# A change to a kernel

A Trainium2 kernel in raw Bass. Each change is traced through the code before it is run; then its result is given, and at the end why.

## The inputs

From the reference program:

~~~python
D_MODEL = 1024
BATCH = 1
SEQ = 128
DEPTH = 1
DEC_BATCH = 1
DEC_SEQ = 256
PAST_LEN = 128
GRID_W = 64
NA_HEADS = 8
NA_HEAD_DIM = 64
NA_WIDTH = NA_HEADS * NA_HEAD_DIM
WIN_H_MAX = 8
WIN_W = 16
COL_BLOCK = 16
COL_SPAN = COL_BLOCK + WIN_W
CTX_Q_BLOCK = 128
FNET_GROUPS = 4
FNET_GROUP_DIM = 64
FNET_WIDTH = FNET_GROUPS * FNET_GROUP_DIM
CONV_WIDTH = 256
CONV_KERNEL = 31
N_BRANCH = 3
IN_COLS = 3 * NA_WIDTH + FNET_WIDTH + 2 * CONV_WIDTH + N_BRANCH * D_MODEL
N_MOD = 6
MOE_GROUPS = 4
EXPERTS_PER_GROUP = 8
N_EXPERTS = MOE_GROUPS * EXPERTS_PER_GROUP
EXPERT_TOPK = 2
EXPERT_HIDDEN = 256
EPS = 1e-6
NEG_INF = -1e30
kernel_name = 'hybrid_na_fnet_conv_hmoe_diffusion_step'
_drawn_inputs = setup_inputs
def setup_inputs(seed: int = 0) -> dict:
    key = jax.random.key(seed)
    ks = iter(jax.random.split(key, 40))
    def nrm(shape, scale):
        return jax.random.normal(next(ks), shape, jnp.float32) * scale
    d = D_MODEL
    return {
        'x_prompt': nrm((BATCH, SEQ, d), 1.0),
        'x_sample': nrm((DEC_BATCH, DEC_SEQ, d), 1.0),
        'cache_k': nrm((DEC_BATCH, DEPTH, NA_HEADS, PAST_LEN, NA_HEAD_DIM), 1.0),
        'cache_v': nrm((DEC_BATCH, DEPTH, NA_HEADS, PAST_LEN, NA_HEAD_DIM), 1.0),
        'c': nrm((DEC_BATCH, d), 1.0),
        'c_ctx': nrm((d,), 1.0),
        'w_mod': nrm((DEPTH, d, N_MOD * d), 0.5 * d ** -0.5),
        'b_mod': nrm((DEPTH, N_MOD * d), 0.02),
        'norm1_g': 1.0 + nrm((DEPTH, d), 0.05),
        'w_in': nrm((DEPTH, d, IN_COLS), d ** -0.5),
        'rpb': nrm((DEPTH, NA_HEADS, 2 * WIN_H_MAX - 1, 2 * WIN_W - 1), 0.1),
        'w_attn_o': nrm((DEPTH, NA_WIDTH, d), NA_WIDTH ** -0.5),
        'w_fnet': nrm((DEPTH, FNET_WIDTH, d), FNET_WIDTH ** -0.5),
        'conv_dw': nrm((DEPTH, CONV_KERNEL, CONV_WIDTH), CONV_KERNEL ** -0.5),
        'conv_b': nrm((DEPTH, CONV_WIDTH), 0.02),
        'conv_ln_g': 1.0 + nrm((DEPTH, CONV_WIDTH), 0.05),
        'conv_ln_b': nrm((DEPTH, CONV_WIDTH), 0.02),
        'w_conv_o': nrm((DEPTH, CONV_WIDTH, d), CONV_WIDTH ** -0.5),
        'w_out': nrm((DEPTH, d, d), d ** -0.5),
        'norm2_g': 1.0 + nrm((DEPTH, d), 0.05),
        'w_group': nrm((DEPTH, d, MOE_GROUPS), d ** -0.5),
        'b_group': nrm((DEPTH, MOE_GROUPS), 0.01),
        'w_router': nrm((DEPTH, d, N_EXPERTS), d ** -0.5),
        'b_router': nrm((DEPTH, N_EXPERTS), 0.01),
        'w1': nrm((DEPTH, N_EXPERTS, d, EXPERT_HIDDEN), d ** -0.5),
        'w3': nrm((DEPTH, N_EXPERTS, d, EXPERT_HIDDEN), d ** -0.5),
        'w2': nrm((DEPTH, N_EXPERTS, EXPERT_HIDDEN, d), EXPERT_HIDDEN ** -0.5),
        'final_g': 1.0 + nrm((d,), 0.05),
    }
def setup_inputs(seed=0):
    import zlib
    import numpy as np
    out = dict(_drawn_inputs(seed))
    spreads = {}
    factors = {'cache_k': 3.934,
     'cache_v': 3.151,
     'rpb': 64.0,
     'conv_b': 8.0,
     'conv_ln_g': 6.199,
     'conv_ln_b': 8.0,
     'norm2_g': 2.68,
     'b_group': 8.0,
     'b_router': 8.0}
    for name, (base, spread) in spreads.items():
        noise = np.random.default_rng([zlib.crc32(name.encode()), seed]).standard_normal(out[name].shape)
        drawn = base * np.exp(spread * noise) if base else spread * noise
        out[name] = __import__('jax').numpy.asarray(drawn.astype(out[name].dtype))
    for name, factor in factors.items():
        out[name] = (out[name] * factor).astype(out[name].dtype)
    return out
~~~

## The kernel

This version passes the check below. Parts that the changes do not touch are left out, as marked.

~~~python
from contextlib import ExitStack
import concourse.bass as bass
from concourse import mybir
F32 = mybir.dt.float32
F32R = mybir.dt.float32r
I32 = mybir.dt.int32
ALU = mybir.AluOpType
ACT = mybir.ActivationFunctionType
AX = mybir.AxisListType.X
P = 128
D = 1024
KT = D // P
NCTX, NLAT = 128, 256
N = NCTX + NLAT
# ... lines 15 to 17 left out
PAIRS = HEADS // 2
GRID_W, GRID_H = 64, 4
NDR = 6
RPB_R, RPB_C = 15, 31
FW, FG = 256, 64
CW, CK = 256, 31
PAD = CK // 2
ZW = PAD + NCTX + PAD + NLAT + PAD
CO = ZW - 2 * PAD
LAT0 = NCTX + PAD
COL_Q, COL_K, COL_V = 0, 512, 1024
COL_F = 1536
COL_C = COL_F + FW
COL_G = COL_C + 2 * CW
GROUPS, EPG, EH = 4, 8, 256
NE = GROUPS * EPG
ROUNDS = (N + P - 1) // P
EPS = 1e-6
NEG = -1e30
RING = 6
SLOT = 2048
CH = SLOT // 2
SPLIT = 4
V_CTX, V_C, V_N1, V_N2, V_BM, V_CB, V_LG, V_LB = 0, 8, 16, 24, 32, 80, 82, 84
V_ROWS = 86
SMALL = ("c_ctx", "c", "norm1_g", "norm2_g", "b_mod", "conv_b", "conv_ln_g", "conv_ln_b")
MOD_FIRST = (0, 4, 1, 5, 2, 6, 3, 7)
MOD_LATER = range(8, 24)
MOD_ORDER = list(MOD_FIRST) + list(MOD_LATER)
SLOTS = [("mod", j) for j in MOD_FIRST]
SLOTS += [("uf", 0), ("uc", 0), ("mod", 8), ("uc", 1), ("mod", 9), ("mod", 10)]
for _i, _s in enumerate((("q", 0), ("k", 0), ("q", 1), ("k", 1), ("v", 0), ("v", 1))):
# ... lines 50 to 56 stand in the diff
SLOTS += [("wo", j) for j in range(4)]
PRE = len(SLOTS)
CHUNKS = []
# ... lines 60 to 66 stand in the diff
    CHUNKS += [("wo", _j, 0), ("wo", _j, 1)]
PRE_CH = len(CHUNKS)
BY_COLUMNS = ("q", "k", "uc", "wo")
SHORT = ("fc", "at")
ITEM = [("A", 0), ("B", 0)]
for _e in range(1, EPG):
    ITEM += [("A", _e), ("B", _e), ("C", _e - 1)]
ITEM += [("C", EPG - 1)]
ITEM_CH = 2 * len(ITEM)
assert len(ITEM) % RING == 0 and ITEM_CH % SPLIT == 0
# ... lines 77 to 83 stand in the diff
    return CHUNKS.index((kind, j, 0))
def chunk_at(kind, j, part):
    return CHUNKS.index((kind, j, part))
def slot_of(i):
    return SLOTS.index(CHUNKS[i][:2])
# ... lines 89 to 95 stand in the diff
    by = POOL_PRE[i]
    return by, sum(b == by for b in POOL_PRE[:i + 1])
def cut_count_item(i):
    if i < 0:
        return cut_count(PRE_CH + i)
    by = POOL_ITEM[i]
    return by, sum(b == by for b in POOL_PRE) + sum(b == by for b in POOL_ITEM[:i + 1])
def parts(kind, j):
    return [("chunk", chunk_at(kind, j, 0)), ("chunk", chunk_at(kind, j, 1))]
WINDOW = parts("uf", 0)
_uc, _later = parts("uc", 0) + parts("uc", 1), []
WINDOW += [_uc[0], ("fpos", 0), _uc[1], ("mod", 8), ("ffeat", 0), ("fpos", 1), _uc[2], ("mod", 9), ("ffeat", 1), _uc[3],
           ("mod", 10), ("glu", 0)]
for _k, _j in (("q", 0), ("k", 0), ("q", 1), ("k", 1), ("v", 0), ("v", 1)):
    _later += parts(_k, _j)
for _i, _c in enumerate(_later):
# ... lines 112 to 134 stand in the diff
          y_prompt, y_sample, new_k, new_v):
    ctx = ExitStack()
    with ctx:
        base = (nc.sbuf_base + 31) // 32 * 32
        top = nc.sbuf_usable_end
        class Region:
            def __init__(self, start, size=None):
                self.start, self.at, self.end = start, start, start + size if size else top
            def tile(self, name, shape, dt=F32):
                size = 4
                for s in shape[1:]:
                    size *= s
                t = nc.alloc_sbuf_tensor_at(name, shape, dt, offset=self.at)
                self.at += (size + 31) // 32 * 32
                assert self.at <= self.end, (name, self.at, self.end)
                return t
        R = Region(base)
        raw = R.tile("raw", [P, RING, SLOT])
        w_hi = R.tile("w_hi", [P, SPLIT, CH], F32R)
        w_lo = R.tile("w_lo", [P, SPLIT, CH], F32R)
        xT = R.tile("xT", [P, KT, N])
        ident = R.tile("ident", [P, P])
        ones = R.tile("ones", [P, P])
        tri = R.tile("tri", [P, P])
        iota_s = R.tile("iota_s", [P, P])
        vec_t = R.tile("vec_t", [P, V_ROWS])
        taps = R.tile("taps", [P, 2, CK])
        cond = R.tile("cond", [P, 2, KT])
        cond_t = R.tile("cond_t", [P, 2, KT])
# ... lines 164 to 180 left out
        h_hi = Rh.tile("h_hi", [P, KT, N], F32R)
        h_lo = Rh.tile("h_lo", [P, KT, N], F32R)
# ... lines 183 to 186 left out
        fn_hi = Rb.tile("fn_hi", [P, 2, N], F32R)
        fn_lo = Rb.tile("fn_lo", [P, 2, N], F32R)
        cv_hi = Rb.tile("cv_hi", [P, 2, N], F32R)
        cv_lo = Rb.tile("cv_lo", [P, 2, N], F32R)
# ... lines 191 to 193 left out
        kT = Rx.tile("kT", [P, PAIRS, N])
# ... lines 195 to 263 left out
        fin = Rm.tile("fin", [P, 8])
        out_tiles = [out_t[:, 0, :], out_t[:, 1, :], hg32[:]]
        ps = ctx.enter_context(nc.psum_tensor("ps", [P, 8, 512], F32))
        def sem(name):
            return ctx.enter_context(nc.semaphore(name))
        raw_ready = [sem(f"raw_ready{i}") for i in range(RING)]
        hi_ready, chunk_done = sem("hi_ready"), sem("chunk_done")
        lo_ready, lo_ready_pool = sem("lo_ready"), sem("lo_ready_pool")
        rows_in, taps_in, x_in, ck_in, cv_in, dft_in, bias_in, gr_in, fg_in = (
            sem(n) for n in ("rows_in", "taps_in", "x_in", "ck_in", "cv_in", "dft_in", "bias_in", "gr_in", "fg_in"))
        ident_step, consts_ready, mask_step = (
            sem(n) for n in ("ident_step", "consts_ready", "mask_step"))
        vec_turned, vec_ready, cond_tanh, cond_ready = (
            sem(n) for n in ("vec_turned", "vec_ready", "cond_tanh", "cond_ready"))
        x_turned, x_ready, sq_ready, ssq_step, std_ready, xn_ready, xn_turned, xn_out = (
            sem(n) for n in ("x_turned", "x_ready", "sq_ready", "ssq_step", "std_ready", "xn_ready", "xn_turned",
                             "xn_out"))
        mod_done, modrow_ready, mod_turned, mod_read = (
            sem(n) for n in ("mod_done", "modrow_ready", "mod_turned", "mod_read"))
        h32_ready, h_hi_ready, h_ready = sem("h32_ready"), sem("h_hi_ready"), sem("h_ready")
        q_ready, k_ready, ck_turned, ck_ready, kctx_turned, kout_ready, store_k, store_v, u_ready, v_ready = (
            sem(n) for n in ("q_ready", "k_ready", "ck_turned", "ck_ready", "kctx_turned", "kout_ready", "store_k",
                             "store_v", "u_ready", "v_ready"))
        fnet_pos, z_ready, fnet_feat, fn_hi_ready, fn_ready = (
            sem(n) for n in ("fnet_pos", "z_ready", "fnet_feat", "fn_hi_ready", "fn_ready"))
        glu_tanh, zpad_zero, z_conv, conv_step, ln_mean, ln_centred, ln_sq, ln_var, ln_std, ln_out, ln_tanh = (
            sem(n) for n in ("glu_tanh", "zpad_zero", "z_conv", "conv_step", "ln_mean", "ln_centred", "ln_sq",
                             "ln_var", "ln_std", "ln_out", "ln_tanh"))
        silu_ready, cv_hi_ready, cv_ready = sem("silu_ready"), sem("cv_hi_ready"), sem("cv_ready")
# ... lines 293 to 300 stand in the diff
                             "grp_shift", "grp_exp", "exp_gap", "exp2"))
        group_hot, ranks, routed = sem("group_hot"), sem("ranks"), sem("routed")
        sel_ready, gathered, hg_out, hg_turned, hg_hi_ready, hg_ready, sel_turned, selT_ready, cmb_ready = (
            sem(n) for n in ("sel_ready", "gathered", "hg_out", "hg_turned", "hg_hi_ready", "hg_ready",
                             "sel_turned", "selT_ready", "cmb_ready"))
        x_std = sem("x_std")
        h2_ready_pool = sem("h2_ready_pool")
        h2_scaled, comb_ready, weighted = sem("h2_scaled"), sem("comb_ready"), sem("weighted")
        silu_e, x2_ready, y_zero, y_last, y_hi_last, y_lo_last, combined_last = (
            sem(n) for n in ("silu_e", "x2_ready", "y_zero", "y_last", "y_hi_last", "y_lo_last", "combined_last"))
        e_tanh, hid_ready, hid_turned, hd_hi_ready, hd_ready, y_hi_ready, y_ready, combined, added = (
            sem(n) for n in ("e_tanh", "hid_ready", "hid_turned", "hd_hi_ready", "hd_ready", "y_hi_ready",
                             "y_ready", "combined", "added"))
        out_turned, out_std, out_ready = sem("out_turned"), sem("out_std"), sem("out_ready")
        store_y = [sem(f"store_y{t}") for t in range(NT)]
        act_step, dve_step = sem("act_step"), sem("dve_step")
        w_mod_v = w_mod[0].rearrange("(k p) c -> p k c", p=P)
        w_in_v = w_in[0].rearrange("(k p) c -> p k c", p=P)
        w_out_v = w_out[0].rearrange("(k p) c -> p k c", p=P)
        w_at_v = w_attn_o[0].rearrange("(k p) c -> p k c", p=P)
        w_fn_v = w_fnet[0].rearrange("(k p) c -> p k c", p=P)
        w_cv_v = w_conv_o[0].rearrange("(k p) c -> p k c", p=P)
        w1_v = w1[0].rearrange("e (k p) f -> e p k f", p=P)
        w3_v = w3[0].rearrange("e (k p) f -> e p k f", p=P)
        w2_v = w2[0].rearrange("e (k p) d -> e p k d", p=P)
        def slot_loads(kind, j, r):
            full = raw[:, r, :].rearrange("p (k c) -> p k c", k=KT)
            halves = raw[:, r, :].rearrange("p (h k c) -> p h k c", h=2, k=KT)
            if kind == "mod":
                return [(full, w_mod_v[:, :, 256 * j:256 * j + 256])]
            if kind in ("q", "k", "v", "uf"):
                c0 = {"q": COL_Q, "k": COL_K, "v": COL_V, "uf": COL_F}[kind] + 256 * j
                return [(full, w_in_v[:, :, c0:c0 + 256])]
            if kind == "uc":
# ... lines 335 to 339 left out
            if kind == "fc":
# ... lines 341 to 345 left out
            if kind == "g12":
# ... lines 347 to 355 left out
        N_LOADS = {"mod": 1, "q": 1, "k": 1, "v": 1, "uf": 1, "uc": 2, "fc": 2, "at": 1, "g0": 2, "g12": 2, "wo": 1, "A": 2, "B": 2, "C": 1}
        seen = [0] * RING
        pre_count = []
        for s, (kind, j) in enumerate(SLOTS):
# ... lines 360 to 363 left out
        for s, (kind, e) in enumerate(ITEM):
# ... lines 365 to 388 left out
        def act_split(act, i):
            (kind, _, part), s = CHUNKS[i], slot_of(i)
            if part == 0:
                act.wait_ge(raw_ready[s % RING], pre_count[s])
            if i >= SPLIT:
                act.wait_ge(chunk_done, i - SPLIT + 1)
            act.activation(cut_chunk(w_hi, kind, i % SPLIT), raw_chunk(kind, s % RING, part), ACT.Copy).then_inc(hi_ready, 1)
# ... lines 396 to 398 left out
        def low_split(eng, i):
            (kind, _, part), s = CHUNKS[i], slot_of(i)
            eng.wait_ge(hi_ready, i + 1)
            eng.tensor_tensor(cut_chunk(w_lo, kind, i % SPLIT), raw_chunk(kind, s % RING, part),
                              cut_chunk(w_hi, kind, i % SPLIT).bitcast(F32), ALU.subtract)\
                .then_inc(lo_ready_pool if POOL_PRE[i] else lo_ready, 1)
        def act_split_item(act, it, i):
            r, b = (PRE + i // 2) % RING, (PRE_CH + i) % SPLIT
            if i % 2 == 0:
                act.wait_ge(raw_ready[r], it * per_item[r] + item_count[i // 2])
            act.wait_ge(chunk_done, it * ITEM_CH + (PRE_CH + i - SPLIT + 1))
            act.activation(w_hi[:, b, :], raw[:, r, CH * (i % 2):CH * (i % 2) + CH], ACT.Copy).then_inc(hi_ready, 1)
# ... lines 411 to 413 left out
        def low_split_item(eng, it, i):
            r, b = (PRE + i // 2) % RING, (PRE_CH + i) % SPLIT
            eng.wait_ge(hi_ready, it * ITEM_CH + (PRE_CH + i + 1))
# ... lines 417 to 422 left out
        for s, (kind, e) in enumerate(ITEM):
            (down_chunks if kind == "C" else up_chunks).setdefault(e, []).extend([2 * s, 2 * s + 1])
        for s, (kind, e) in enumerate(ITEM):
# ... lines 426 to 438 left out
        def _(sp):
# ... lines 440 to 443 left out
            for s, (kind, j) in enumerate(SLOTS):
# ... lines 445 to 452 left out
                if s >= RING:
                    before, of = SLOTS[s - RING]
                    if before == "mod":
                        sp.wait_ge(mod_done, MOD_ORDER.index(of) + 1)
                    else:
                        for by_pool in (False, True):
                            mine = [i for i, c in enumerate(CHUNKS) if c[:2] == (before, of) and POOL_PRE[i] == by_pool]
# ... lines 460 to 463 left out
            def item(it, g):
                for s, (kind, e) in enumerate(ITEM):
                    last = 2 * (s - RING) + 1
                    if POOL_ITEM[last] or POOL_ITEM[last - 1]:
                        sp.wait_ge(chunk_done, it * ITEM_CH + (PRE_CH + last + 1))
# ... lines 469 to 483 left out
        def _(pool):
# ... lines 485 to 496 left out
            for i in range(first_chunk("v")):
                if POOL_PRE[i]:
# ... lines 499 to 511 left out
            for i in range(first_chunk("v"), PRE_CH):
                if POOL_PRE[i]:
# ... lines 514 to 520 left out
            pool.wait_ge(mg_ready, KT)
# ... lines 522 to 532 left out
        def _(act):
# ... lines 534 to 540 left out
            def split_to(n):
                nonlocal split_at
                while split_at < min(n, PRE_CH):
                    act_split(act, split_at)
                    split_at += 1
# ... lines 546 to 554 left out
            def mod_row(n):
# ... lines 556 to 558 left out
                act.activation(modrow[:, n % 2, :], mod_out(n), ACT.Copy).then_inc(modrow_ready, 1)
            def high_h(p):
                for k in (2 * p, 2 * p + 1):
                    act.wait_ge(h32_ready, k + 1)
                    act.activation(h_hi[:, k, :], h32[:, k, :], ACT.Copy).then_inc(h_hi_ready, 1)
# ... lines 564 to 570 left out
            for k in range(KT):
                act.wait_ge(x_turned, k + 1)
                act.activation(xT[:, k, :], ps[:, 6 + k % 2, 0:N], ACT.Copy).then_inc(x_ready, 1)
# ... lines 574 to 599 left out
            def ln_act(stage):
# ... lines 601 to 603 left out
                elif stage == 3:
                    act.wait_ge(ln_var, 1)
                    act.activation(crs[:], ps[:, 5, 0:CO], ACT.Sqrt, bias=eps_t[:, 0:1], scale=1.0 / CW).then_inc(ln_std, 1)
                elif stage == 6:
                    act.wait_ge(ln_out, 1)
                    act.activation(csq[:], acc[:], ACT.Tanh, scale=0.5).then_inc(ln_tanh, 1)
                elif stage == 7:
                    act.wait_ge(silu_ready, 1)
                    for at, o in ((0, 0), (LAT0, NCTX)):
                        w = NCTX if o == 0 else NLAT
                        act.activation(cv_hi[:, :, o:o + w], acc[:, :, at:at + w], ACT.Copy, scale=0.5)\
                            .then_inc(cv_hi_ready, 1)
            def turned_copy(u):
                h, part = u // 3, u % 3
                act.wait_ge(turned, u + 1)
                if h >= 1:
                    act.wait_ge(pv_done, h)
                if part == 0:
                    act.activation(ptc[:], ps[:, 5 + u % 2, 0:P], ACT.Copy).then_inc(turned_out, 1)
                else:
                    act.activation(ptl[:, :, part - 1, :], ps[:, 5 + u % 2, 0:3 * P].rearrange("p (a q) -> p a q", a=3),
                                   ACT.Copy).then_inc(turned_out, 1)
            for what, n in WINDOW:
                if what == "chunk":
                    kind, j, part = CHUNKS[n]
                    split_to(n + 4)
                    if kind == "q":
                        act.wait_ge(chunk_done, n + 1)
                        if n == first_chunk("q"):
# ... lines 633 to 638 stand in the diff
                    ln_act(n)
                elif what == "ckt":
                    act.wait_ge(ck_turned, 1)
                    act.activation(ckT[:].rearrange("p a n -> p (a n)"), ps[:, 5, :], ACT.Copy).then_inc(ck_ready, 1)
                elif what == "kout":
                    act.wait_ge(kout_ready, 1)
                    act.dma_start(new_k[0, 0].rearrange("h n d -> n h d"), k_out[:].rearrange("p (h d) -> p h d", h=HEADS))\
                        .then_inc(store_k, 16)
                elif what == "modend":
                    act.wait_ge(v_ready, 2)
                    act.dma_start(new_v[0, 0].rearrange("h n d -> n h d"),
                                  v_tok[:, 0, :].rearrange("p (h d) -> p h d", h=HEADS)).then_inc(store_v, 16)
                elif what == "glu":
                    act.wait_ge(chunk_done, first_chunk("uc", n) + 2)
                    act.wait_ge(zpad_zero, 1)
                    act.activation(csq[:, n, 0:N], ps[:, 4 + 2 * n, 0:N], ACT.Tanh, scale=0.5).then_inc(glu_tanh, 1)
                elif what == "fpos":
                    act.wait_ge(fnet_pos, 2 * n + 1)
                    if n == 1:
                        act.wait_ge(fnet_feat, 1)
                    act.activation(z_cs[:, :, 0:NCTX], ps[:, 0, 0:2 * NCTX].rearrange("p (a n) -> p a n", a=2), ACT.Copy)
                    act.wait_ge(fnet_pos, 2 * n + 2)
                    act.activation(z_cs[:, :, NCTX:N], ps[:, 1, 0:2 * NLAT].rearrange("p (a n) -> p a n", a=2), ACT.Copy)\
                        .then_inc(z_ready, 1)
                elif what == "ffeat":
                    act.wait_ge(fnet_feat, n + 1)
                    act.activation(fn_hi[:, n, :], ps[:, 2, 0:N], ACT.Copy).then_inc(fn_hi_ready, 1)
                elif what == "unit" and n < UNITS:
                    exp_unit(n)
                elif what == "turn" and 0 <= n:
                    if n < UNITS:
                        turned_copy(n)
                    if n and n % 6 == 0:
# ... lines 672 to 683 stand in the diff
                elif what == "g2":
                    i = chunk_at("g12", n, 1)
                    split_to(i + 4)
                    act.wait_ge(chunk_done, i + 1)
                    if n >= 1:
                        act.wait_ge(mg2_done, n)
                    act.activation(th[:, 1, :], ps[:, 0, 0:N], ACT.Tanh, scale=0.5).then_inc(gate_tanh, 1)
            act.wait_ge(store_v, 16)
            for d in range(KT):
                i = chunk_at("g0", d // 2, d % 2)
                split_to(i + 4)
                act.wait_ge(chunk_done, i + 1)
                if d == 0:
                    act.wait_ge(mg2_done, KT)
                if d >= 2:
                    act.wait_ge(merged, d - 1)
                act.activation(th[:, d % 2, :], ps[:, 3 + d % 2, 0:N], ACT.Tanh, scale=0.5).then_inc(gate_tanh, 1)
                if d >= 1:
                    act.wait_ge(merged, d)
                    act.activation(mg_hi[:, d - 1, :], mgp[:, d - 1, :], ACT.Copy, scale=0.5).then_inc(mg_hi_ready, 1)
            act.wait_ge(merged, KT)
            act.activation(mg_hi[:, KT - 1, :], mgp[:, KT - 1, :], ACT.Copy, scale=0.5).then_inc(mg_hi_ready, 1)
            link(act.activation(stats[:, 0, 7:8], eps_t[:, 0:1], ACT.Sqrt))
            for n in range(KT):
                split_to(WO_CH + n + 4)
                act.wait_ge(x1_ready, n + 1)
                square(n, xT[:, n, :])
            act.wait_ge(ssq_step, KT)
            act.activation(rstd[:], ps[:, 0, 0:N], ACT.Sqrt, bias=eps_t[:, 0:1], scale=1.0 / D).then_inc(std_ready, 1)
            for k in range(KT):
# ... lines 714 to 719 left out
                ins.then_inc(h2_ready, 1)
            act.wait_ge(logits, 1)
            act.activation(lgT[:], ps[0:GROUPS + NE, 3, 0:N], ACT.Copy).then_inc(logits_out, 1)
            tok_banks = (0, 4, 6)
            for t in range(NT):
                act.wait_ge(h2_turned, t + 1)
                act.activation(ht_hi[:, t, :], ps[:, tok_banks[t]:tok_banks[t] + 2, :].rearrange("p a n -> p (a n)"),
                               ACT.Copy).then_inc(ht_hi_ready, 1)
# ... lines 728 to 731 left out
            def hg_copy(nx, bank=5):
                act.wait_ge(gathered, nx + 1)
                act.activation(hg32[:], ps[:, bank:bank + 2, :].rearrange("p a n -> p (a n)"), ACT.Copy).then_inc(hg_out, 1)
            def hg_high(nx, bank=5):
                act.wait_ge(hg_turned, nx + 1)
                act.activation(hg_hi[:].rearrange("p k s -> p (k s)"), ps[:, bank:bank + 2, :].rearrange("p a n -> p (a n)"),
                               ACT.Copy).then_inc(hg_hi_ready, 1)
# ... lines 739 to 741 left out
            def item(it, g):
# ... lines 743 to 745 left out
                act.activation(cmb[:], ps[:, 7, 0:EPG], ACT.Copy).then_inc(cmb_ready, 1)
                def tanh_e(e):
                    act.wait_ge(chunk_done, it * ITEM_CH + PRE_CH + up_chunks[e][3] + 1)
# ... lines 749 to 751 left out
                def hd_high(e):
                    act.wait_ge(hid_turned, it * EPG + e + 1)
                    act.activation(hd_hi[:].rearrange("p a n -> p (a n)"), ps[:, 4, 0:2 * P], ACT.Copy).then_inc(hd_hi_ready, 1)
                for what, e, part, i in order:
# ... lines 756 to 763 left out
                    if i == 0:
                        act.wait_ge(y_zero, 1)
                        act.wait_ge(chunk_done, it * ITEM_CH + PRE_CH)
                        act.activation(y_hi[:], ps[:, 2:4, :].rearrange("p a n -> p (a n)"), ACT.Copy)\
                            .then_inc(y_hi_ready, 1)
                    if what == "up" and part == 2 and e == SEL_TURN:
                        act.wait_ge(sel_turned, it + 1)
                        act.activation(selT[:], ps[:, 7, P:4 * P], ACT.Copy).then_inc(selT_ready, 1)
# ... lines 772 to 778 left out
            for half in range(2):
                act.activation(y_hi[:, 512 * half:512 * half + 512], ps[:, 2 + half, :], ACT.Copy).then_inc(y_hi_last, 1)
# ... lines 781 to 789 left out
        def _(dve):
# ... lines 791 to 797 left out
            def split_to(n):
                nonlocal split_at
                while split_at < min(n, PRE_CH):
                    if not POOL_PRE[split_at]:
                        low_split(dve, split_at)
                    split_at += 1
# ... lines 804 to 831 left out
            for p in range(KT // 2):
# ... lines 833 to 844 left out
                for k in (2 * p, 2 * p + 1):
                    dve.wait_ge(h_hi_ready, k + 1)
                    dve.tensor_tensor(h_lo[:, k, :], h32[:, k, :], h_hi[:, k, :].bitcast(F32), ALU.subtract)\
                        .then_inc(h_ready, 1)
# ... lines 849 to 893 left out
            def ln_dve(stage):
# ... lines 895 to 906 left out
                    dve.wait_ge(ln_centred, 1)
                    dve.wait_ge(ln_sq, 1)
                    for a in range(2):
                        link(dve.tensor_tensor(acc[:, a, :], acc[:, a, :], crs[:], ALU.mult))
                    for a in range(2):
                        ins = dve.tensor_scalar(acc[:, a, :], acc[:, a, :], vec_t[:, V_LG + a:V_LG + a + 1],
                                                vec_t[:, V_LB + a:V_LB + a + 1], ALU.mult, ALU.add)
                        if a == 0:
                            link(ins)
                        else:
                            ins.then_inc(ln_out, 1)
                elif stage == 6:
                    dve.wait_ge(ln_out, 1)
                    dve.wait_ge(ln_tanh, 1)
                    dve.scalar_tensor_tensor(out=acc[:], in0=csq[:], scalar=1.0, in1=acc[:], op0=ALU.add, op1=ALU.mult)\
                        .then_inc(silu_ready, 1)
                elif stage == 8:
                    for i, (at, o) in enumerate(((0, 0), (LAT0, NCTX))):
                        w = NCTX if o == 0 else NLAT
                        dve.wait_ge(cv_hi_ready, i + 1)
                        dve.scalar_tensor_tensor(out=cv_lo[:, :, o:o + w], in0=acc[:, :, at:at + w], scalar=0.5,
                                                 in1=cv_hi[:, :, o:o + w].bitcast(F32), op0=ALU.mult, op1=ALU.subtract)\
                            .then_inc(cv_ready, 1)
            for what, n in WINDOW:
                if what == "chunk":
                    kind, j, part = CHUNKS[n]
                    split_to(n + 4)
                    if kind in ("uf", "v") and part == 1:
# ... lines 935 to 944 stand in the diff
                    conv_taps(n)
                elif what == "kout":
                    dve.wait_ge(kctx_turned, 1)
                    dve.tensor_copy(k_out[:], ps[:, 6, :]).then_inc(kout_ready, 1)
                elif what == "ln":
                    ln_dve(n)
                elif what == "modend":
                    dve.wait_ge(mod_turned, 24)
                    mod_finish(16, 32, 7, 256)
                    norm_scale(scale2[:], 32, KT, V_N2)
                    dve.tensor_copy(stats[:, 1, 7:8], eps_t[:]).then_inc(mod_read, 1)
                elif what == "glu":
                    dve.wait_ge(glu_tanh, n + 1)
                    for i, (a, b, which) in enumerate(SEG):
                        at = PAD if which == 0 else PAD + LAT0
                        ins = dve.scalar_tensor_tensor(out=zpad[:, n, at:at + b - a], in0=csq[:, n, a:b], scalar=1.0,
                                                       in1=ps[:, 3 + 2 * n, a:b], op0=ALU.add, op1=ALU.mult)
                        if i == 0:
                            link(ins)
                        else:
                            ins.then_inc(z_conv, 1)
                elif what == "ffeat":
                    dve.wait_ge(fn_hi_ready, n + 1)
                    dve.tensor_tensor(fn_lo[:, n, :], ps[:, 2, 0:N], fn_hi[:, n, :].bitcast(F32), ALU.subtract)\
                        .then_inc(fn_ready, 1)
                    if n == 1:
                        dve.memset(zpad[:].rearrange("p a z -> p (a z)"), 0.0).then_inc(zpad_zero, 1)
                        dve.wait_ge(zpad_zero, 1)
                elif what == "unit":
                    if n < UNITS:
                        max_unit(n)
                    if 1 <= n <= UNITS:
                        normalise_unit(n - 1)
                elif what == "turn" and n > 0 and n % 6 == 0:
                    pair = n // 6 - 1
# ... lines 980 to 996 stand in the diff
                    dve.tensor_tensor(mgp[:, n, :], mgp[:, n, :], mt[:], ALU.add).then_inc(mg2_done, 1)
            def merge_low(d):
                dve.wait_ge(mg_hi_ready, d + 1)
                dve.scalar_tensor_tensor(out=mg_lo[:, d, :], in0=mgp[:, d, :], scalar=0.5,
                                         in1=mg_hi[:, d, :].bitcast(F32), op0=ALU.mult, op1=ALU.subtract)\
                    .then_inc(mg_ready, 1)
            for d in range(KT):
                i = chunk_at("g0", d // 2, d % 2)
                split_to(i + 4)
                if d >= 1:
                    merge_low(d - 1)
                dve.wait_ge(gate_tanh, 2 * KT + d + 1)
                if d == 0:
                    dve.wait_ge(mg2_done, KT)
                link(dve.scalar_tensor_tensor(out=mt[:], in0=th[:, d % 2, :], scalar=1.0, in1=ps[:, 1 + d % 2, 0:N],
                                              op0=ALU.add, op1=ALU.mult))
                dve.tensor_tensor(mgp[:, d, :], mgp[:, d, :], mt[:], ALU.add).then_inc(merged, 1)
            merge_low(KT - 1)
            for n in range(KT):
                split_to(WO_CH + n + 4)
                dve.wait_ge(chunk_done, WO_CH + n + 1)
                for a, b, which in SEG:
                    ins = dve.scalar_tensor_tensor(out=xT[:, n, a:b], in0=ps[:, 5 + n % 2, a:b],
                                                   scalar=modT[:, 16 + n, which:which + 1], in1=xT[:, n, a:b],
                                                   op0=ALU.mult, op1=ALU.add)
                ins.then_inc(x1_ready, 1)
            dve.wait_ge(x1_ready, KT)
            dve.wait_ge(std_ready, 1)
# ... lines 1025 to 1027 left out
            split_to(PRE_CH)
# ... lines 1029 to 1164 left out
        def _(pe):
# ... lines 1166 to 1169 left out
            def column_chunk(i, bank, x_hi, x_lo, k0=0, kn=KT, x_ready=None):
                b = i % SPLIT
                for k in range(k0, k0 + kn):
                    if x_ready is not None:
                        pe.wait_ge(x_ready, k + 1)
                    w = slice(P * k, P * k + P)
                    ins = three(ps[:, bank, 0:N], w_hi[:, b, w], w_lo[:, b, w], x_hi[:, k - k0, :], x_lo[:, k - k0, :],
                                k == k0, k == k0 + kn - 1)
                return ins
            def token_chunk(i):
                b, half = i % SPLIT, CHUNKS[i][2]
                for k in range(4):
                    w = slice(256 * k, 256 * k + 256)
                    if i < 2:
                        pe.wait_ge(h_ready, 4 * half + k + 1)
                    for t in range(NT):
                        x = slice(P * t, P * t + P)
                        ins = three(ps[:, t, 0:256], h_hi[:, 4 * half + k, x], h_lo[:, 4 * half + k, x],
                                    w_hi[:, b, w], w_lo[:, b, w], half == 0 and k == 0, half == 1 and k == 3)
                return ins
            def mod_slot(n):
                s = SLOTS.index(("mod", MOD_ORDER[n]))
# ... lines 1192 to 1248 left out
            def score_unit(u):
# ... lines 1250 to 1254 left out
                if part == 0:
                    pe.matmul(ps[:, bank, 0:NCTX], qT[rows, pair, 0:NCTX], kT[rows, pair, 0:NCTX], start=True, stop=True)\
# ... lines 1257 to 1259 left out
                pe.matmul(ps[:, bank, 0:NLAT], q, kT[rows, pair, NCTX:N], start=True, stop=True)
# ... lines 1261 to 1269 left out
            def pv_unit(u):
# ... lines 1271 to 1275 left out
                if h == 0:
                    pe.wait_ge(v_ready, 2)
# ... lines 1278 to 1300 left out
            def short_chunk(i, bank, x_hi, x_lo, k0, kn):
                b = i % SPLIT
                for k in range(kn):
                    w = slice(P * (k0 + k), P * (k0 + k) + P)
                    ins = three(ps[:, bank, 0:N], w_hi[:, b, w], w_lo[:, b, w], x_hi[:, k, :], x_lo[:, k, :],
                                k == 0, k == kn - 1)
                return ins
            for what, n in WINDOW:
                if what == "chunk":
                    kind, j, part = CHUNKS[n]
                    wait_lo(pe, n)
                    if kind in ("uf", "v"):
                        if kind == "v" and part == 0:
                            pe.wait_ge(k_ready, 4) if j == 0 else pe.wait_ge(v_ready, j)
                            pe.wait_ge(fn_ready, 2)
                        token_chunk(n).then_inc(chunk_done, 1)
                    elif kind == "uc":
                        column_chunk(n, 3 + 2 * j + part, h_hi, h_lo).then_inc(chunk_done, 1)
                    else:
                        if kind == "q":
                            pe.wait_ge(z_ready, 2) if j == 0 else pe.wait_ge(k_ready, part + 1)
                        else:
                            pe.wait_ge(q_ready, 2 * j + part + 1)
                        column_chunk(n, part, h_hi, h_lo).then_inc(chunk_done, 1)
# ... lines 1325 to 1337 left out
                elif what == "kout":
                    pe.wait_ge(k_ready, 4)
                    for pair in range(PAIRS):
                        ins = pe.transpose(ps[:, 6, P * pair:P * pair + P], kT[:, pair, 0:NCTX], ident[:])
                    ins.then_inc(kctx_turned, 1)
                elif what == "ln":
                    ln_pe(n)
                elif what == "fpos":
                    if n == 0:
                        pe.wait_ge(u_ready, 1)
                        pe.wait_ge(dft_in, 16 * 4)
                    else:
                        pe.wait_ge(z_ready, 1)
                    f = slice(P * n, P * n + P)
                    pe.matmul(ps[:, 0, 0:2 * NCTX], u_tok[:, 0, f], ctx_w[:], start=True, stop=True).then_inc(fnet_pos, 1)
                    for a in range(2):
                        ins = pe.matmul(ps[:, 1, 0:2 * NLAT], u_tok[:, 1 + a, f], lat_w[:, a, :], start=a == 0, stop=a == 1)
                    ins.then_inc(fnet_pos, 1)
                elif what == "ffeat":
                    pe.wait_ge(z_ready, n + 1)
                    if n == 1:
                        pe.wait_ge(fn_ready, 1)
                    for a in range(2):
                        ins = pe.matmul(ps[:, 2, 0:N], feat_w[:, a, :], z_cs[:, a, :], start=a == 0, stop=a == 1)
                    ins.then_inc(fnet_feat, 1)
                elif what == "unit" and n < UNITS:
                    if n == 0:
                        pe.wait_ge(z_conv, 2)
                    score_unit(n)
                elif what == "pv" and n >= 0:
                    pv_unit(n)
                elif what == "turn" and 0 <= n < UNITS:
                    if n == 0:
# ... lines 1371 to 1399 stand in the diff
                if d == 0:
                    pe.wait_ge(at_ready, PAIRS)
                    pe.wait_ge(mg2_done, KT)
                if d >= 2:
                    pe.wait_ge(merged, d - 1)
                short_chunk(i, 1 + d % 2, at_hi, at_lo, 0, 4).then_inc(chunk_done, 1)
                i = chunk_at("g0", d // 2, d % 2)
                wait_lo(pe, i)
                if d == 0:
                    pe.wait_ge(exps, UNITS)
                if d >= 2:
                    pe.wait_ge(gate_tanh, 2 * KT + d - 1)
                column_chunk(i, 3 + d % 2, h_hi, h_lo).then_inc(chunk_done, 1)
            for n in range(KT + 1):
                if n < KT:
                    wait_lo(pe, WO_CH + n)
                    if n == 0:
                        pe.wait_ge(turned_out, UNITS)
                    if n >= 2:
                        pe.wait_ge(x1_ready, n - 1)
                    column_chunk(WO_CH + n, 5 + n % 2, mg_hi, mg_lo, x_ready=mg_ready if n == 0 else None)\
                        .then_inc(chunk_done, 1)
                if n >= 1:
                    ssq(n - 1, 0)
            pe.wait_ge(gr_in, 64)
            tok_banks = (0, 4, 6)
            for k in range(KT):
                if k in H2_BY_POOL:
                    pe.wait_ge(h2_ready_pool, H2_BY_POOL.index(k) + 1)
                else:
                    pe.wait_ge(h2_ready, sum(q not in H2_BY_POOL for q in range(k + 1)))
# ... lines 1431 to 1473 left out
            def item(it, g):
# ... lines 1475 to 1480 left out
                for what, e, part, i in order:
                    b = (PRE_CH + i) % SPLIT
                    wait_lo_item(pe, it, i)
                    if what == "up":
# ... lines 1485 to 1495 left out
                        ins.then_inc(chunk_done, 1)
# ... lines 1497 to 1505 left out
                    else:
# ... lines 1507 to 1517 left out
                        ins.then_inc(chunk_done, 1)
# ... lines 1519 to 1583 left out
~~~

## The check

Each version is built for the chip and then run in the instruction-level simulator with its race detector on. The run must end, and the outputs must be finite and agree with the reference within bounds. A version can fail by a data race, a semaphore race, a deadlock, NaN or inf, wrong values, a read of memory that it has not written, or a refusal by the build. The simulator fills memory that was never written with NaN and refuses most reads of bytes that still belong to an earlier tile.

## Change 1, to the kernel above

~~~diff
--- before.py
+++ after.py
@@ -50,7 +50,7 @@
     SLOTS += [_s, ("mod", 11 + 2 * _i), ("mod", 12 + 2 * _i)]
 SLOTS += [("mod", 23)]
 for _i in range(2):
-    SLOTS += [("fc", _i)] + [("g12", 4 * _i + _d) for _d in range(4)]
+    SLOTS += [("g12", 4 * _i), ("fc", _i)] + [("g12", 4 * _i + _d) for _d in range(1, 4)]
 for _i in range(2):
     SLOTS += [("at", _i), ("g0", 2 * _i), ("g0", 2 * _i + 1)]
 WO0 = len(SLOTS)
@@ -60,7 +60,7 @@
 for _k, _j in [("uf", 0), ("uc", 0), ("uc", 1)] + [(_k, _j) for _j in range(2) for _k in ("q", "k")] + [("v", 0), ("v", 1)]:
     CHUNKS += [(_k, _j, 0), (_k, _j, 1)]
 for _d in range(KT):
-    CHUNKS += [("fc", _d // 4, _d % 4), ("g12", _d, 0), ("g12", _d, 1)]
+    CHUNKS += [("g12", _d, 0), ("g12", _d, 1), ("fc", _d // 4, _d % 4)]
 for _d in range(KT):
     CHUNKS += [("at", _d // 4, _d % 4), ("g0", _d // 2, _d % 2)]
 for _j in range(4):
@@ -77,7 +77,7 @@
 COMBINE0 = 4
 POOL_PHASE = 3
 H2_BY_POOL = (1, 4, 6)
-TAPS_PER_CHUNK = 9
+TAPS_PER_CHUNK = 7
 SEL_TURN = 4
 UNITS = 3 * HEADS
 def first_chunk(kind, j=0):
@@ -89,7 +89,7 @@
 def last_chunk(s):
     return max(i for i, c in enumerate(CHUNKS) if c[:2] == SLOTS[s])
 POOL_ITEM = [i % 6 == POOL_PHASE for i in range(ITEM_CH)]
-POOL_PRE = [CHUNKS[i][0] in ("uf", "uc", "q", "k", "v") for i in range(PRE_CH)]
+POOL_PRE = [False] * PRE_CH
 POOL_PRE[-2 * RING:] = POOL_ITEM[-2 * RING:]
 WO_CH = first_chunk("wo")
 def cut_count(i):
@@ -112,23 +112,21 @@
     WINDOW += [_c, ("mod", 11 + _i)]
     if _i == 0:
         WINDOW += [("glu", 1), ("ckt", 0)]
-    elif _i < 8:
+    elif _i < 10:
+        WINDOW += [("kout", 0)] if _i == 8 else []
         WINDOW += [("taps", TAPS_PER_CHUNK)]
-    elif _i == 8:
-        WINDOW += [("kout", 0)]
-    elif _i == 9:
+    elif _i == 10:
         WINDOW += [("ln", 1), ("ln", 2)]
-    elif _i == 10:
+    elif _i == 11:
         WINDOW += [("ln", 3), ("ln", 4)]
 WINDOW += [("mod", 23), ("ln", 5), ("ln", 6)]
 def unit_events(u):
     return [("unit", u), ("pv", u - 3), ("turn", u - 2)]
 WINDOW += unit_events(0) + [("modend", 0), ("ln", 7), ("ln", 8)]
 for _d in range(KT):
-    WINDOW += unit_events(3 * _d) if _d else []
-    WINDOW += [("of", _d), ("g1", _d)] + unit_events(3 * _d + 1) + [("oc", _d), ("g2", _d)] + unit_events(3 * _d + 2)
-    WINDOW += [("mg2", _d)]
-for _u in range(UNITS, UNITS + 3):
+    WINDOW += [("g1", _d)] + unit_events(3 * _d + 1) + [("g2", _d)] + unit_events(3 * _d + 2)
+    WINDOW += [("fc", _d)] + unit_events(3 * _d + 3) + [("mg", _d)]
+for _u in range(UNITS + 1, UNITS + 3):
     WINDOW += unit_events(_u)
 def build(nc, x_prompt, x_sample, cache_k, cache_v, small_rows, w_mod, w_in, rpb, w_attn_o, w_fnet, conv_dw,
           w_conv_o, w_out, w_group, b_group, w_router, b_router, w1, w3, w2, final_g, dft_lat, dft_ctx, dft_feat,
@@ -293,8 +291,8 @@
         scores, negmax, exps, probs_ready, turned, turned_out, pv_done, at_hi_ready, at_ready = (
             sem(n) for n in ("scores", "negmax", "exps", "probs_ready", "turned", "turned_out", "pv_done",
                              "at_hi_ready", "at_ready"))
-        g1_done, gate_tanh, mg1_done, mg2_done, merged, mg_hi_ready, mg_ready, x1_ready, h2_ready = (
-            sem(n) for n in ("g1_done", "gate_tanh", "mg1_done", "mg2_done", "merged", "mg_hi_ready", "mg_ready", "x1_ready",
+        gate_tanh, mg1_done, mg2_done, merged, mg_hi_ready, mg_ready, x1_ready, h2_ready = (
+            sem(n) for n in ("gate_tanh", "mg1_done", "mg2_done", "merged", "mg_hi_ready", "mg_ready", "x1_ready",
                              "h2_ready"))
         logits, logits_out, logits_turned, h2_turned, ht_hi_ready, ht_ready, grp_shift, grp_exp, exp_gap, exp2 = (
             sem(n) for n in ("logits", "logits_out", "logits_turned", "h2_turned", "ht_hi_ready", "ht_ready",
@@ -633,6 +631,9 @@
                             act.wait_ge(h_ready, KT)
                         act.activation(qT[:, 2 * j + part, :], ps[:, part, 0:N], ACT.Copy, scale=HD ** -0.5)\
                             .then_inc(q_ready, 1)
+                    elif kind == "k":
+                        act.wait_ge(chunk_done, n + 1)
+                        act.activation(kT[:, 2 * j + part, :], ps[:, part, 0:N], ACT.Copy).then_inc(k_ready, 1)
                 elif what == "mod":
                     mod_row(n)
                 elif what == "ln":
@@ -672,12 +673,12 @@
                         pair = n // 6 - 1
                         act.wait_ge(pv_done, 2 * pair + 2)
                         act.activation(at_hi[:, pair, :], ps[:, 7, 0:N], ACT.Copy).then_inc(at_hi_ready, 1)
-                elif what == "of":
-                    split_to(first_chunk("fc") + 3 * n + 4)
+                elif what == "fc":
+                    split_to(chunk_at("fc", n // 4, n % 4) + 4)
                 elif what == "g1":
                     i = chunk_at("g12", n, 0)
                     split_to(i + 4)
-                    act.wait_ge(g1_done, n + 1)
+                    act.wait_ge(chunk_done, i + 1)
                     if n >= 1:
                         act.wait_ge(mg1_done, n)
                     act.activation(th[:, 0, :], ps[:, 0, 0:N], ACT.Tanh, scale=0.5).then_inc(gate_tanh, 1)
@@ -935,10 +936,6 @@
                         dve.wait_ge(chunk_done, n + 1)
                         dst = u_tok[:] if kind == "uf" else v_tok[:, :, 256 * j:256 * j + 256]
                         dve.tensor_copy(dst, ps[:, 0:3, 0:256]).then_inc(u_ready if kind == "uf" else v_ready, 1)
-                    if kind == "k":
-                        dve.wait_ge(chunk_done, n + 1)
-                        dve.wait_ge(h_ready, KT)
-                        dve.tensor_copy(kT[:, 2 * j + part, :], ps[:, part, 0:N]).then_inc(k_ready, 1)
                 elif what == "taps":
                     if conv_n == 0:
                         dve.wait_ge(z_conv, 2)
@@ -980,17 +977,17 @@
                     dve.wait_ge(at_hi_ready, pair + 1)
                     dve.tensor_tensor(at_lo[:, pair, :], ps[:, 7, 0:N], at_hi[:, pair, :].bitcast(F32), ALU.subtract)\
                         .then_inc(at_ready, 1)
-                elif what == "of":
-                    split_to(first_chunk("fc") + 3 * n + 4)
                 elif what == "g1":
                     split_to(chunk_at("g12", n, 0) + 4)
                 elif what == "g2":
                     split_to(chunk_at("g12", n, 1) + 4)
-                    dve.wait_ge(gate_tanh, 2 * n + 1)
+                elif what == "fc":
+                    split_to(chunk_at("fc", n // 4, n % 4) + 4)
+                elif what == "mg":
+                    dve.wait_ge(gate_tanh, 2 * n + 2)
+                    dve.wait_ge(chunk_done, chunk_at("fc", n // 4, n % 4) + 1)
                     dve.scalar_tensor_tensor(out=mgp[:, n, :], in0=th[:, 0, :], scalar=1.0, in1=ps[:, 2, 0:N],
                                              op0=ALU.add, op1=ALU.mult).then_inc(mg1_done, 1)
-                elif what == "mg2":
-                    dve.wait_ge(gate_tanh, 2 * n + 2)
                     dve.wait_ge(mg1_done, n + 1)
                     link(dve.scalar_tensor_tensor(out=mt[:], in0=th[:, 1, :], scalar=1.0, in1=ps[:, 1, 0:N],
                                                   op0=ALU.add, op1=ALU.mult))
@@ -1371,29 +1368,24 @@
                         pe.wait_ge(ln_std, 1)
                         pe.wait_ge(kout_ready, 1)
                     turn_unit(n)
-                elif what == "of":
+                elif what == "fc":
                     i = chunk_at("fc", n // 4, n % 4)
                     wait_lo(pe, i)
-                    if n == 0:
-                        pe.wait_ge(v_ready, 2)
-                    else:
-                        pe.wait_ge(mg1_done, n)
-                    short_chunk(i, 2, fn_hi, fn_lo, 0, 2)
-                elif what == "oc":
-                    i = chunk_at("fc", n // 4, n % 4)
                     if n == 0:
                         pe.wait_ge(cv_ready, 2)
                     else:
                         pe.wait_ge(mg2_done, n)
-                    short_chunk(i, 1, cv_hi, cv_lo, 2, 2).then_inc(chunk_done, 2)
+                    short_chunk(i, 2, fn_hi, fn_lo, 0, 2)
+                    short_chunk(i, 1, cv_hi, cv_lo, 2, 2).then_inc(chunk_done, 1)
                 elif what in ("g1", "g2"):
                     i = chunk_at("g12", n, what == "g2")
                     wait_lo(pe, i)
                     g = 2 * n + (what == "g2")
                     if g >= 1:
                         pe.wait_ge(gate_tanh, g)
-                    ins = column_chunk(i, 0, h_hi, h_lo)
-                    ins.then_inc(chunk_done, 1) if what == "g2" else ins.then_inc(g1_done, 1)
+                    else:
+                        pe.wait_ge(v_ready, 2)
+                    column_chunk(i, 0, h_hi, h_lo).then_inc(chunk_done, 1)
             for d in range(KT):
                 i = chunk_at("at", d // 4, d % 4)
                 wait_lo(pe, i)
~~~

### Trace

**Step 1. Diff hunks in order.**
- `SLOTS`: `g12` 4i now precedes `fc` i; raw ring order changes, total unchanged.
- `CHUNKS`: per d, `g12` 0, `g12` 1, `fc` instead of `fc` first; w_hi/w_lo indices change.
- `TAPS_PER_CHUNK` 9 to 7.
- `POOL_PRE` all False apart from the last 12 chunks; low cuts move from Pool to DVE, so `lo_ready` counts change.
- `WINDOW`: taps on `_i` 1..9, kout at 8, ln at 10 and 11; the d loop becomes g1, unit, g2, unit, fc, unit, mg.
- Semaphore `g1_done` removed.
- ACT gains the kT copy (banks 0/1, `k_ready`); DVE loses it.
- ACT "fc" and "g1" waits; DVE "g2" and "mg2" become "mg".
- PE "of" and "oc" become one "fc" (banks 2, 1); g1/g2 (bank 0) both raise `chunk_done`.

**Step 2. Raw ring.** Call the first `g12` slot a. New order: a = g12_0, a+1 = fc0, a+2..a+4 = g12_1..3, a+5 = g12_4, a+6 = fc1, a+7..a+9 = g12_5..7. Does a load need a slot whose last cut comes after it? a+6 reuses a, which is spent by d=0, while fc1 is wanted at d=4. a+7 (g12_5) reuses fc0, whose last part is cut at d=2, before d=5. a+12 (g0_1) reuses fc1, last cut at d=6, and is wanted at d=2 of the next section. At the front, a reuses mod 19 and a+1 reuses mod 20, handled at `_i` 8 and 9. The first `g12` cut is forced at v0 part 1 (n=11, `_i`=9, `split_to(15)`), after mod 19; fc0 is chunk 16, forced at n=13 (`_i`=11), after mod 20. At n=11 the SP queue must also have issued everything before slot a, including mod23 in a-1, which reuses a-7 = v0. v0 part 1 is chunk 11, cut by the event at n=8. No cycle.

**Step 3. `chunk_done` numbering.** Could the count drift from chunk index? Formerly fc raised 2 and g1 none. Now g1, g2 and fc raise one each, in the PE order g1(d), g2(d), fc(d), which equals the `CHUNKS` order. Three per d both ways, so `PRE_CH` totals hold. In fc the first `short_chunk` has no increment, but the Trainium skill's TensorE page says matmuls complete in program order, so the second one's increment covers bank 2.

**Step 4. Low cuts on DVE.** Is there a DVE/ACT/PE cycle? At chunk n, `split_to(n + 4)` makes DVE wait for `hi_ready` n+4. ACT's cut of n+3 waits `chunk_done` n, which needs PE chunk n-1; its low cut was made at DVE event n-4. n=0: cuts 0..3 need no `chunk_done`. n=6 (q0 part 0): cut 9 needs chunk 5. At g1(d), i=14+3d: cut i+3 needs chunk i-1 = fc(d-1), which waits `mg2_done` d-1, raised at mg(d-2), earlier on DVE. At fc(d), cut i+3 needs g2(d), which waits `gate_tanh` 2d+1 from ACT's earlier g1. No cycle. w_lo reuse is ordered through `hi_ready`, since ACT waited `chunk_done` before rewriting w_hi. Counts come from `sum(b == by for b in POOL_PRE[:i + 1])`, so they follow the new list. Pool lines 499 to 511 are left out, so nothing is concluded about them.

**Step 5. kT on ACT.** Removed waits: `chunk_done` n+1 and `h_ready` KT. ACT has its own `act.wait_ge(chunk_done, n + 1)`. The `h_ready` wait stands in the q branch at `n == first_chunk("q")`, earlier on the same queue. What else lies under kT is left out.
- Bank reuse: q1 part 0 on PE waits `k_ready` 1, after the ACT read of bank 0; v0 waits `k_ready` 4 and `fn_ready` 2.
- Did `k_ready` from DVE also protect another bank? kout writes bank 6, whose former reader is ACT's glu 1 tanh (`4 + 2 * n` = 6). ACT is strict FIFO per the skill and that tanh precedes the k copies, so `k_ready` 4 covers it. DVE's glu 1 reads bank 5, which kout does not touch.
- ACT reading fp32 PSUM and writing fp32 SBUF is legal.

**Step 6. Taps.** `_i` 1..9 gives 9 × 7 = 63 against 2 × 31 = 62; before, 7 × 9 = 63. Both overshoot by one, so the left-out `conv_taps` already meets an overshoot. ln 1 follows at `_i` 10, after the last taps. kout still precedes ln.

**Step 7. Gate buffers.** Bank 0: g1(0) waits `v_ready` 2, covering DVE's last read of banks 0 to 2. Later gates wait `gate_tanh` g: g2(0) needs 1, g1(1) needs 2, g2(7) needs 15. th[:, 0] is rewritten after `mg1_done` n; th[:, 1] after `mg2_done` n.

Banks 2 and 1: fc(0) follows g1(0) on PE, hence after `v_ready` 2, and waits `cv_ready` 2. fc(n) waits `mg2_done` n only. Does that cover the bank 2 read? DVE waits `mg1_done` n+1 before the bank 1 product, and the add raising `mg2_done` comes after it, so both reads are over.

**Step 8. mg on DVE.** It waits `gate_tanh` 2n+2, covering both tanh tiles, and `chunk_done` of fc, covering banks 1 and 2. n=0 needs `gate_tanh` 2; n=7 needs 16. ACT's g1(n+1) waits `mg1_done` n+1, raised in mg(n), earlier in the window. Between fc and mg stands unit 3d+3: for d < 7 DVE waits for scores issued by PE after fc(d), and fc(d) needs no mg later than mg(d-1). That closes the loop question.

**Step 9. Units.** unit 0 stands alone, d=0 gives 1, 2, 3, d=7 gives 22, 23, 24, then 25 and 26. Each occurs once and in order. The at section still waits `mg2_done` KT and `gate_tanh` 2·KT + d + 1; 16 gates were issued, so the numbering fits.

**Step 10. Weighing.** No fault is met. The riskiest new access is ACT's kT write, closed for its bank by `act.wait_ge(chunk_done, n + 1)` and for the earlier h work by the q-branch `h_ready` wait. The left-out Pool lines and the memory layout under kT remain a small doubt. The forecast is a pass.

Verdict before the run: it passes the check (chance of passing: 86 in 100).

### Result

The version passed the check. It also gave the right result on a Trainium2 chip.

## Why change 1 passed

A near version failed with a data race:

~~~text
PsumBankConflict: PSUM bank conflict (core 0): PE WRITE(ps) and the earlier DVE READ(ps) both use PSUM bank 0, partitions 0-31, and nothing orders them: the earlier instruction is DVE instruction #153 and engine PE is only synchronized with DVE instructions through #151.
Prior Instruction I-2489 : DVE TensorCopy wait:S[chunk_done]>=18 out=[dt.float32@v_tok_86_set+256:[[1536, 128], [512, 3], [1, 256]]] in=[dt.float32@ps_set:[[4096, 128], [512, 3], [1, 256]]]  update:S[v_ready]++1
[cut]
~~~

From that version to this one:

~~~diff
--- before.py
+++ after.py
@@ -1373,5 +1373,4 @@
                     wait_lo(pe, i)
                     if n == 0:
-                        pe.wait_ge(v_ready, 2)
                         pe.wait_ge(cv_ready, 2)
                     else:
@@ -1385,4 +1384,6 @@
                     if g >= 1:
                         pe.wait_ge(gate_tanh, g)
+                    else:
+                        pe.wait_ge(v_ready, 2)
                     column_chunk(i, 0, h_hi, h_lo).then_inc(chunk_done, 1)
             for d in range(KT):
~~~

The easiest place to break was bank 0 at the first gate. Chunk 17, `("v", 1, 1)`, ends the v products, and DVE then reads banks 0 to 2 with `dve.tensor_copy(dst, ps[:, 0:3, 0:256])`, raising `v_ready` to 2. Before the change, "of" came first in the section and its `pe.wait_ge(v_ready, 2)` on the PE queue also covered g1(0). Now g1(0), chunk 18, comes first and writes bank 0 through `column_chunk(i, 0, h_hi, h_lo)`.

`wait_lo` does not order that write after the copy: DVE cuts chunk 18 at the event of chunk 15, before the copy at the event of chunk 17. The line that does is the new `else: pe.wait_ge(v_ready, 2)`.

The near version kept this wait in "fc", which PE issues after both gates of d=0. Its message names the v copy (`wait:S[chunk_done]>=18`, `update:S[v_ready]++1`), DVE #153, with PE synchronized only through #151, against a PE write in bank 0. The PE instruction is not printed; it is likely g1(0). The rule comes from the message and from the skill's PSUM page: two engines on one bank and quadrant must be ordered.

The trace in hindsight. Step 7 decided it: "g1(0) waits `v_ready` 2". Its last step instead called ACT's kT write the riskiest access, though the near run points at bank 0.

Step 2 misnumbers chunks, since 18 precede the first `g12`. "n=11, `_i`=9, `split_to(15)`" should be n=15 and `split_to(19)`, and the later "At n=11" should be n=15 as well. "fc0 is chunk 16, forced at n=13" should be chunk 20 at n=17. "v0 part 1 is chunk 11, cut by the event at n=8" should be chunk 15, cut at n=12. In step 4, "i=14+3d" should be 18+3d. The no-cycle conclusions survive.

Steps 4, 5, 6 and 8 left Pool lines, memory under kT, `conv_taps` and score waits partly unseen. The pass settles those for this run.

To carry over. When a change reorders which consumer first rewrites a PSUM bank, check that the wait for the bank's last reader moves to the new first writer, and that no low-cut wait is counted on to cover a copy issued after that cut.
